# A change to a kernel

A Trainium2 kernel in raw Bass. Each change is traced through the code before it is run; then its result is given, and at the end why.

## The inputs

From the reference program:

~~~python
D_MODEL = 1024
BATCH = 1
SEQ = 1024
DEPTH = 2
CTX_LEN = 256
GRID_W = 64
HEAD_DIM = 64
A_Q_HEADS = 8
A_KV_HEADS = 2
A_GROUP = A_Q_HEADS // A_KV_HEADS
WINDOW = 128
ATTN_BLOCK = 128
ROPE_BASE = 10000.0
GLA_HEADS = 4
GLA_DK = 64
GLA_DV = 128
GLA_RANK = 16
GLA_TAU = 16.0
GLA_CHUNK = 64
A_Q_W = A_Q_HEADS * HEAD_DIM
A_KV_W = A_KV_HEADS * HEAD_DIM
GLA_K_W = GLA_HEADS * GLA_DK
GLA_V_W = GLA_HEADS * GLA_DV
EVEN_SPLITS = (A_Q_W, A_KV_W, A_KV_W, GLA_K_W, GLA_K_W, GLA_V_W, GLA_V_W, 2 * GLA_RANK)
EVEN_IN = sum(EVEN_SPLITS)
MIX_W = A_Q_W + GLA_V_W
CONV_W = 3
N_GROUPS = 4
EXPERTS_PER_GROUP = 8
N_EXPERTS = N_GROUPS * EXPERTS_PER_GROUP
TOP_K = 2
D_EXPERT = 512
MOE_BLOCK = 128
N_EVEN = (DEPTH + 1) // 2
N_ODD = DEPTH // 2
DEEPNORM_ALPHA = (2.0 * DEPTH) ** 0.25
DEEPNORM_BETA = (8.0 * DEPTH) ** -0.25
LN_EPS = 1e-5
RMS_EPS = 1e-6
kernel_name = 'hybrid_dit_swa_gla_shortconv_hmoe'
_drawn_inputs = setup_inputs
def setup_inputs(seed: int = 0) -> dict:
    key = jax.random.key(seed)
    ks = jax.random.split(key, 25)
    D = D_MODEL
    def nrm(k, shape, s):
        return jax.random.normal(k, shape, jnp.float32) * s
    return {
        'x': nrm(ks[0], (BATCH, SEQ, D), 1.0),
        'c': nrm(ks[1], (BATCH, D), 1.0),
        'ctx': nrm(ks[2], (BATCH, CTX_LEN, D), 1.0),
        'c_ctx': nrm(ks[3], (D,), 1.0),
        'w_in_even': nrm(ks[4], (N_EVEN, D, EVEN_IN), D ** -0.5),
        'w_out_even': nrm(ks[5], (N_EVEN, MIX_W, D), MIX_W ** -0.5 * DEEPNORM_BETA),
        'attn_sink': nrm(ks[6], (N_EVEN, A_Q_HEADS), 1.0),
        'gla_wa2': nrm(ks[7], (N_EVEN, 2, GLA_RANK, GLA_K_W), GLA_RANK ** -0.5),
        'gla_ba': nrm(ks[8], (N_EVEN, 2, GLA_K_W), 0.1),
        'gla_norm_w': 1.0 + nrm(ks[9], (N_EVEN, GLA_V_W), 0.02),
        'w_in_odd': nrm(ks[10], (N_ODD, D, 3 * D), D ** -0.5),
        'conv_w': nrm(ks[11], (N_ODD, CONV_W, D), CONV_W ** -0.5),
        'conv_b': nrm(ks[12], (N_ODD, D), 0.02),
        'w_out_odd': nrm(ks[13], (N_ODD, D, D), D ** -0.5 * DEEPNORM_BETA),
        'ada_w': nrm(ks[14], (DEPTH, D, 6 * D), 0.5 * D ** -0.5),
        'ada_b': nrm(ks[15], (DEPTH, 6 * D), 0.02),
        'ln_w': 1.0 + nrm(ks[16], (DEPTH, 2, D), 0.02),
        'ln_b': nrm(ks[17], (DEPTH, 2, D), 0.02),
        'router_wg': nrm(ks[18], (DEPTH, D, N_GROUPS), D ** -0.5),
        'router_bg': nrm(ks[19], (DEPTH, N_GROUPS), 0.01),
        'router_we': nrm(ks[20], (DEPTH, D, N_EXPERTS), D ** -0.5),
        'router_be': nrm(ks[21], (DEPTH, N_EXPERTS), 0.01),
        'moe_w1': nrm(ks[22], (DEPTH, N_EXPERTS, D, D_EXPERT), D ** -0.5),
        'moe_w3': nrm(ks[23], (DEPTH, N_EXPERTS, D, D_EXPERT), D ** -0.5),
        'moe_w2': nrm(ks[24], (DEPTH, N_EXPERTS, D_EXPERT, D), D_EXPERT ** -0.5 * DEEPNORM_BETA),
    }
def setup_inputs(seed=0):
    import zlib
    import numpy as np
    out = dict(_drawn_inputs(seed))
    spreads = {}
    factors = {'ctx': 7.578,
     'c_ctx': 4.34,
     'attn_sink': 64.0,
     'gla_wa2': 6.463,
     'gla_ba': 8.0,
     'gla_norm_w': 64.0,
     'conv_b': 21.867,
     'ada_b': 3.816,
     'router_bg': 58.212,
     'router_be': 56.04}
    for name, (base, spread) in spreads.items():
        noise = np.random.default_rng([zlib.crc32(name.encode()), seed]).standard_normal(out[name].shape)
        drawn = base * np.exp(spread * noise) if base else spread * noise
        out[name] = __import__('jax').numpy.asarray(drawn.astype(out[name].dtype))
    for name, factor in factors.items():
        out[name] = (out[name] * factor).astype(out[name].dtype)
    return out
~~~

## The kernel

This version passes the check below. Parts that the changes do not touch are left out, as marked.

~~~python
from contextlib import ExitStack
import numpy as np
import concourse.bass as bass
from concourse import mybir
D, SEQ, CTX, DEPTH = 1024, 1024, 256, 2
P = 128
NT, NTC = SEQ // P, (SEQ + CTX) // P
KC = D // P
EVEN_IN = 2336
Q0, K0, V0, GQ0, GK0, GV0, R0, G0 = 0, 512, 640, 768, 1024, 1280, 1792, 2304
HEADS, HD = 8, 64
GH, DV = 4, 128
NE, NG, DE = 32, 4, 512
# ... lines 14 to 53 left out
ALPHA = (2.0 * DEPTH) ** 0.25
# ... lines 55 to 104 left out
def program(nc, T, out):
    f32, i32 = mybir.dt.float32, mybir.dt.int32
    ALU, ACT, AX = mybir.AluOpType, mybir.ActivationFunctionType, mybir.AxisListType
    MUL, ADD, SUB, MAX, MIN = ALU.mult, ALU.add, ALU.subtract, ALU.max, ALU.min
    ctx = ExitStack()
    with ctx:
        sems = {}
        def S(name):
            if name not in sems:
                sems[name] = ctx.enter_context(nc.semaphore(name))
            return sems[name]
        def sb(name, shape, dt=f32):
            return ctx.enter_context(nc.sbuf_tensor(name, shape, dt))
# ... lines 118 to 125 left out
            def wait(self):
                self.eng.wait_ge(self.sem, self.n)
        bigA = sb("bigA", [P, 24576])
# ... lines 129 to 131 left out
        gate = sb("gate", [P, 2, D])
        lnwb = sb("lnwb", [P, 2 * D])
        lnw, lnb = lnwb[:, 0:D], lnwb[:, D:]
# ... lines 135 to 139 left out
        ints = sb("ints", [P, 226], i32)
        banks = [ctx.enter_context(nc.psum_tensor(f"bank{b}", [P, 1024], f32)) for b in range(4)]
        def bank(b, n=1):
            return banks[b // 2][:, (b % 2) * 512:(b % 2 + n) * 512]
        def cc(name):
            lo, hi = C_AT[name]
            return cst[:, lo:hi]
        ident = cc("ident")
        def at(big, off, *shape):
            n = int(np.prod(shape))
            v = big[:, off:off + n]
            if len(shape) == 1:
                return v
            names = "abcd"[:len(shape)]
            return v.rearrange(f"p ({' '.join(names)}) -> p {' '.join(names)}", **dict(zip(names[1:], shape[1:])))
        def wide(ap, shape):
            return ap.to_broadcast(shape)
        smoff = [0]
        def col(n):
            smoff[0] += n
            assert smoff[0] <= 512
            return small[:, smoff[0] - n:smoff[0]]
        craw = col(16).rearrange("p (s k) -> p s k", s=2)
        condx = col(16).rearrange("p (s k) -> p s k", s=2)
        modc = col(32).rearrange("p (m k s) -> p m k s", m=2, k=KC)
        modx = col(80).rearrange("p (r k) -> p r k", k=KC)
        biasc = col(96).rearrange("p (l m k) -> p l m k", l=2, k=KC)
        sink, nsink = col(8), col(8)
        nmin, rsum, rden = (col(6).rearrange("p (j g) -> p j g", j=3) for _ in range(3))
        dlx = col(16).rearrange("p (j s r c) -> p j s r c", j=2, s=2, r=2)
        ms = col(32)
        rms = col(32)
        bn6 = col(24).rearrange("p (j s) -> p j s", j=2)
# ... lines 173 to 178 stand in the diff
        gidx = ints[:, 100:102]
        sidx = ints[:, 102:104]
# ... lines 181 to 184 left out
        h_dram = [nc.dram_tensor(f"h_rows{l}", [SEQ, D], f32, kind="Internal").ap() for l in range(DEPTH)]
        y_dram = [nc.dram_tensor(f"y_rows{l}", [ROWS, D], f32, kind="Internal").ap() for l in range(DEPTH)]
        proj = at(bigA, 0, NTC, EVEN_IN)
# ... lines 188 to 200 left out
        hh = at(bigC, 0, NT, D)
# ... lines 202 to 207 left out
        prT = at(bigB, 4096, 2, 2, 640)
        unit_p = at(bigB, 6656, 2, 2, P)
# ... lines 210 to 216 stand in the diff
        w2_at = [w.rearrange("p (k n) -> p k n", k=DE // P // 2) for w in wslot]
        w13_over = [at(bigA, 4096 * n, KC, 512) for n in range(2)]
        w2_over = at(bigA, 8192, DE // P, D)
        xg = at(bigB, 0, 2, D)
        xT = at(bigB, 2048, 2, KC, P)
        yo = at(bigB, 4096, 2, D)
# ... lines 223 to 225 left out
        rbias = at(bigB, 8480, NG + NE)
# ... lines 227 to 232 left out
        zt1 = at(bigA, 16384, 2, D)
# ... lines 234 to 246 left out
        u1T = at(bigB, 0, KC, SEQ)
# ... lines 248 to 293 left out
        def mod_of(l, sub, s=0):
            if l == 0 and sub == 0:
# ... lines 296 to 301 stand in the diff
        def _(sp):
            def load(dst, src, name, **how):
                sp.dma_start(dst, src, **how).then_inc(S(name), 16)
            def x_tile(t):
                if t >= 3:
                    sp.wait_ge(S("u_T"), t - 2)
                src = T["x"][0, t * P:(t + 1) * P, :] if t < NT else T["ctx"][0, (t - NT) * P:(t - NT + 1) * P, :]
                load(xring[t % 3], src, f"x_in{t % 3}")
            load(craw[:, 0, :], T["c"].rearrange("o (p k) -> (o p) k", k=KC), "cond_in")
            load(craw[:, 1, :], T["c_ctx"].rearrange("(p k) -> p k", k=KC), "cond_in")
            ada_k = [T["ada_w"][l].rearrange("(p k) n -> p k n", k=KC) for l in range(DEPTH)]
# ... lines 313 to 343 left out
            load(cst[:, C_FIRST:], T["const_f"][:, C_FIRST:], "const_in")
            sp.wait_ge(S("wa2_zero"), 1)
            load(wa2x[0:16, 0:256], T["gla_wa2"][0, 0], "wa2_in")
            load(wa2x[16:32, 256:512], T["gla_wa2"][0, 1], "wa2_in")
            load(wa2x[32:33, :], T["gla_ba"][0].rearrange("(o d) n -> o (d n)", o=1), "wa2_in")
            load(sink, T["attn_sink"][0:1, :].to_broadcast([P, HEADS]), "wa2_in")
            for m in range(3):
                load(convp[:, m, :], T["conv_w"][0, m].rearrange("(c p) -> p c", p=P), "wa2_in",
# ... lines 352 to 357 stand in the diff
            for n in range(30, 40):
                ada_part(n)
# ... lines 360 to 362 left out
            load(normw[:, :], T["gla_norm_w"][0:1, :].to_broadcast([P, GH * DV]), "wa2_in")
            def ln_params(l, j):
                load(lnw, T["ln_w"][l, j:j + 1, :].to_broadcast([P, D]), "ln_in")
                load(lnb, T["ln_b"][l, j:j + 1, :].to_broadcast([P, D]), "ln_in")
            w_a = T["w_out_even"][0, 0:512].rearrange("(g r d) n -> g d r n", g=2, d=HD)
# ... lines 368 to 378 left out
            for t in range(NT):
                if t >= 2:
                    sp.wait_ge(S("res"), t - 1)
# ... lines 382 to 386 left out
            for l in range(DEPTH):
                for t in range(NT):
                    sp.wait_ge(S("ln"), 2 * l * NT + t + 1)
                    sp.dma_start(h_dram[l][t * P:(t + 1) * P, :], hh[:, t]).then_inc(S("h_out"), 16)
                ln_params(l, 1)
                for n, (m, h, q) in enumerate(PIECES):
# ... lines 393 to 403 left out
                    src = T[("moe_w1", "moe_w3", "moe_w2")[m]][l].rearrange("e (p h k) n -> p e h (k n)", p=P, h=2)[:, :, h]
                    if q < 2:
                        src = src[:, q, :]
                    else:
                        e = sp.value_load(order[0:1, q:q + 1], min_val=0, max_val=NE - 1)
                        src = src[:, bass.ds(e, 1), :].squeeze(1)
# ... lines 410 to 417 left out
                with sp.Fori(0, OVER // 2) as i:
                    with sp.If(2 * i < n_over):
                        for o in (2 * i, 2 * i + 1):
                            e = sp.value_load(ov[0:1, bass.ds(o, 1)], min_val=0, max_val=NE - 1)
                            for m, name in enumerate(("moe_w1", "moe_w3", "moe_w2")):
                                src = T[name][l].rearrange("e (p k) n -> p e (k n)", p=P)
# ... lines 424 to 440 left out
                if l == DEPTH - 1:
                    for t in range(NT):
                        sp.wait_ge(S("ln"), (2 * l + 1) * NT + t + 1)
                        sp.dma_start(out[0, t * P:(t + 1) * P, :], hh[:, t]).then_inc(S("out_done"), 16)
                    sp.wait_ge(S("out_done"), 16 * NT)
                    return
                sp.wait_ge(S("ln"), 2 * NT)
# ... lines 448 to 462 left out
        def _(pe):
            mm, tp = nc.tensor.matmul, nc.tensor.transpose
# ... lines 465 to 522 left out
            def side(t):
# ... lines 524 to 531 left out
                if t < NT:
                    pe.wait_ge(S("rope"), t + 1)
                    for r in range(4):
                        for g in range(2):
                            mm(bank(b)[HD * g:HD * g + HD, r * P:(r + 1) * P],
# ... lines 537 to 539 left out
                        tp(bank(b + 1)[:, (2 + r) * P:(3 + r) * P], proj[:, t, GQ0 + r * P:GQ0 + (r + 1) * P], ident)
# ... lines 541 to 547 stand in the diff
                pe.wait_ge(S("k_ev"), NTC)
                if lo:
                    pe.wait_ge(S("gate_d"), lo)
                for n in range(lo, hi):
                    mm(bank(3 + n - lo), lowT[0:33, gate_order[n], :], wa2x[:, :], start=True, stop=True)\
# ... lines 553 to 584 left out
            def probs_T(p, g):
# ... lines 586 to 592 left out
                for k, t in keys:
                    dst = bank(1)[:, P + k * P:2 * P + k * P] if k < 3 else bank(3)[:, P + (k - 3) * P:2 * P + (k - 3) * P]
# ... lines 595 to 702 left out
            for slot in range(SLOTS_ALL):
# ... lines 704 to 710 left out
                    values(slot - 3)
# ... lines 712 to 718 stand in the diff
                    pe.wait_ge(S("tile_d"), n)
                transposes(hh[:, t], 6).then_inc(S("tile_T"), 1)
            def logits(l, t):
# ... lines 722 to 737 stand in the diff
                if t >= 2:
                    pe.wait_ge(S("res"), NT + t - 1)
                for n in range(2):
# ... lines 741 to 751 stand in the diff
                    pe.wait_ge(S("mix_a"), t)
# ... lines 753 to 755 left out
            def mixed_product(t):
                def half(k0, lhs):
                    for n in range(2):
# ... lines 759 to 765 stand in the diff
                    pe.wait_ge(S("pt_a"), 2 * PAIRS)
                    pe.wait_ge(S("pt_d"), 2 * PAIRS)
                else:
                    if t >= 2:
                        pe.wait_ge(S("res"), t - 1)
                half(0, proj[:, t, 0:512].rearrange("p (k i) -> p k i", k=4))
# ... lines 772 to 774 left out
                    pe.wait_ge(S("wout_g"), 16)
# ... lines 776 to 789 stand in the diff
                rank = bank(2)[:, 0:NT * NE]
                mm(rank, cc("strict"), chosen, start=True, stop=False, skip_group_check=True)
                for t in range(NT - 1):
                    src = chosen[:, t * NE:(t + 1) * NE].unsqueeze(1)
                    mm(rank[:, (t + 1) * NE:].rearrange("p (t e) -> p t e", e=NE), cc("ones"),
                       wide(src, [P, NT - 1 - t, NE]), start=False, stop=(t == NT - 2), skip_group_check=True)
                for t in range(NT):
                    last = mm(bank(3)[:, 0:NE], cc("ones"), chosen[:, t * NE:(t + 1) * NE], start=(t == 0),
# ... lines 798 to 873 left out
            def conv_chunk(i, j):
                c = 2 * i + j
                pe.wait_ge(S(f"wc_in{j}"), 48 * (i + 1))
                for half in range(2):
                    pe.wait_ge(S("conv_a"), 2 * c + half + 1)
                    pe.wait_ge(S("conv_d"), 2 * c + half + 1)
# ... lines 880 to 884 left out
            def combined(l, t):
# ... lines 886 to 888 left out
                if t >= 2:
                    pe.wait_ge(S("nrm"), NT * (2 * l + 1) + t - 1)
                for n in range(2):
                    cols_n = slice(n * 512, (n + 1) * 512)
                    dst = bank(4 + 2 * (t % 2) + n)
                    mm(dst, alpha_i[:, :], hback[:, t % 2, cols_n], start=True, stop=False)
                    for k in range(2):
# ... lines 896 to 902 stand in the diff
                if t >= 2:
                    pe.wait_ge(S("tile_a"), n - 1)
                    pe.wait_ge(S("tile_d"), n - 1)
                transposes(hh[:, t], 2 * (t % 2)).then_inc(S("tile_T"), 1)
            moe(0)
            gate_rows(2, diag1[:, 0], 0)
# ... lines 909 to 917 stand in the diff
            with pe.Fori(0, KC // 2) as i:
                for j in range(2):
                    conv_chunk(i, j)
            pe.wait_ge(S("z_ok"), KC + 2)
# ... lines 922 to 928 stand in the diff
                combined(1, t)
        @block.scalar
        def _(act):
            A = Steps(act, "act_step")
            go = nc.scalar.activation
            def modulated(dst, b, mod, done, k0=0, k1=4):
                shift, scale = mod
                for k in range(k0, k1):
                    last = go(dst[:, k, :], bank(b + k // 4)[:, (k % 4) * P:(k % 4 + 1) * P], ACT.Identity,
                              bias=shift[:, k:k + 1], scale=scale[:, k:k + 1])
                last.then_inc(S(done), 1)
            def gate_row(n, j, b):
                act.wait_ge(S("gate_rows"), n + 1)
                dst = gate[:, j, :].rearrange("p (q k) -> p k q", k=KC)
# ... lines 943 to 946 left out
            go(condx, craw, ACT.Exp, scale=-1.0).then_inc(S("cond_a"), 1)
            act.wait_ge(S("ada_mm"), 1)
            go(mrow, bank(0), ACT.Copy).then_inc(S("cond_a"), 1)
            act.wait_ge(S("cond_ok"), 2)
            def u_tile(t):
                act.wait_ge(S("u_T"), t + 1)
                dst, mod = uT[:, :, t * P:(t + 1) * P], mod_of(0, 0, int(t >= NT))
# ... lines 954 to 958 left out
            for n, (g, t) in enumerate(units):
                if by_act(n):
                    lo, w = unit_cols(g, t)
                    act.wait_ge(S("proj_mm"), n + 1)
                    go(proj[:, t, lo:lo + w], bank(n % 3)[:, 0:w], ACT.Copy).then_inc(S("proj_a"), 1)
# ... lines 964 to 968 left out
                if 0 <= n - side_from < NT:
                    t = n - side_from
                    act.wait_ge(S("side_T"), t + 1)
                    go(proj[:, t, 0:512], bank(4 + 2 * (t % 2)), ACT.Copy).then_inc(S("q_ev"), 1)
                if n == last_unit[3]:
                    for t in range(NT):
# ... lines 975 to 977 left out
                        go(r_gate, r_gate, ACT.Silu).then_inc(S("r_silu"), 1)
                if n in lots:
# ... lines 980 to 989 left out
                    for home in homes:
                        go(home, home, ACT.Ln, bias=1.0).then_inc(S("gate_ln"), 1)
# ... lines 992 to 998 left out
            def probs_out(p, g):
# ... lines 1000 to 1003 left out
                go(prT[:, p % 2, g, lo:384], bank(1)[:, P + lo:512], ACT.Copy).then_inc(S("pt_a"), 1)
            def decays(n, lat):
# ... lines 1006 to 1017 left out
                go(exp_rest[:, :, :].rearrange("p s k -> p (s k)"), bank(6), ACT.Exp).then_inc(S("g_rest"), 1)
            for slot in range(SLOTS_ALL):
# ... lines 1020 to 1025 left out
                if 3 <= slot < PAIRS + 3 and (slot - 3) % 4 == 3:
                    n = (slot - 3) // 4
                    act.wait_ge(S("pv_mm"), slot - 2)
                    go(proj[:, n, 0:512], bank(4), ACT.Copy).then_inc(S("o_ev"), 1)
# ... lines 1030 to 1033 left out
                elif 0 <= m < NT // 2 and stage == 3:
                    act.wait_ge(S("g_o"), m + 1)
                    for u in range(2):
                        for s in range(2):
                            last = go(mixG[gla_tiles(m)[s]].rearrange("p (r u v) -> p u r v", r=2, u=2)[:, u],
                                      bank((5, 7)[u])[:, s * 256:(s + 1) * 256].rearrange("p (r v) -> p r v", r=2), ACT.Copy)
                    last.then_inc(S("g_oe_a"), 1)
                if 2 <= slot < PAIRS + 2:
# ... lines 1042 to 1053 stand in the diff
                act.wait_ge(S("route_d"), 2 * l + 2)
                go(rc8[6], rc8[5], ACT.Exp).then_inc(S("route_a"), 1)
                def rows_T(b, j):
                    act.wait_ge(S(f"x_T{l}"), b + 1)
                    modulated(xT[:, j], 2, mod_of(l, 1), f"xT_ev{l}")
                def silu(b):
                    act.wait_ge(S(f"h_mm{l}"), 4 * b + 2)
                    go(sg, bank(0), ACT.Silu).then_inc(S(f"silu_a{l}"), 1)
                def gated(b):
                    act.wait_ge(S(f"g_T{l}"), b + 1)
                    go(gT[:, 0:2, :].rearrange("p k i -> p (k i)"), bank(4)[:, 0:256], ACT.Copy).then_inc(S(f"gT_ev{l}"), 1)
                rows_T(0, 0)
                for b in range(NB):
# ... lines 1067 to 1071 left out
                    rows_T(b + 1, (b + 1) % 2)
                gated(NB - 1)
                def block_of(i, j):
# ... lines 1075 to 1077 left out
                    rows_T(b + 1, 1 - j)
                    gated(b)
# ... lines 1080 to 1115 stand in the diff
                for j in range(2):
                    c = 2 * i + j
                    for half in range(2):
                        act.wait_ge(S("conv_mm"), 2 * c + half + 1)
                        if half == 0:
                            act.wait_ge(S("z_ok"), c + 1)
# ... lines 1122 to 1131 stand in the diff
                combined(1, t)
        @block.vector
        def _(dve):
# ... lines 1135 to 1140 left out
            def modulated(dst, b, mod, done):
                shift, scale = mod
                for k in range(4, KC):
                    last = v.tensor_scalar(dst[:, k, :], bank(b + 1)[:, (k - 4) * P:(k - 3) * P],
                                           scale[:, k:k + 1], shift[:, k:k + 1], MUL, ADD)
                last.then_inc(S(done), 1)
# ... lines 1147 to 1172 left out
            for r in range(10):
                for n in range(4):
                    dve.wait_ge(S(f"ada_in{n}"), 16 * (r + 2))
                    for k in range(2 * n, 2 * n + 2):
                        part = ada_ring[n][:, k % 2, :]
# ... lines 1178 to 1196 left out
            def rotate(t):
# ... lines 1198 to 1212 left out
                v.tensor_tensor(x2, tmp[2], tmp[3], ADD).then_inc(S("rope"), 1)
# ... lines 1214 to 1238 left out
            def score_max(p, g):
# ... lines 1240 to 1244 left out
                v.tensor_tensor_reduce(out=sc[:, p % 3, g, lo:hi], in0=banks[g][:, lo:hi], in1=cc("mask")[:, lo:hi],
                                       scale=-HD ** -0.5, scalar=nsink[:, 4 * g + r:4 * g + r + 1], op0=ADD, op1=MIN,
# ... lines 1247 to 1256 left out
            def carry(n, f, b):
# ... lines 1258 to 1262 left out
                src, dst = 2 * q + f, (2 * q + 1, 2 * (1 - q))[f]
# ... lines 1264 to 1285 left out
            def gla_sum(m):
                dve.wait_ge(S("g_o"), m + 1)
                dve.wait_ge(S("g_oe_a"), NT // 2)
                for u in range(2):
                    for s in range(2):
                        dst = mixG[gla_tiles(m)[s]].rearrange("p (r u v) -> p u r v", r=2, u=2)[:, u]
                        last = v.tensor_tensor(dst, dst, bank((5, 7)[u])[:, s * 256:(s + 1) * 256]
                                               .rearrange("p (r v) -> p r v", r=2), ADD)
                last.then_inc(S("g_oe_d"), 1)
                dve.wait_ge(S("g_oe_d"), m - 3)
                for t in gla_tiles(m):
                    for h in range(GH):
                        o = mixG[t][:, h * DV:(h + 1) * DV]
                        last = v.tensor_tensor_reduce(out=gates_log[t][:, h * DV:(h + 1) * DV], in0=o, in1=o, scale=1.0, scalar=0.0, op0=MUL, op1=ADD,
# ... lines 1300 to 1306 stand in the diff
            dve.wait_ge(S("nsink"), 1)
            for slot in range(SLOTS_ALL):
# ... lines 1309 to 1337 left out
            for t in range(NT):
                for h in range(GH):
                    o = mixG[t][:, h * DV:(h + 1) * DV]
# ... lines 1341 to 1354 stand in the diff
                V(v.reciprocal(rs[:, j:j + 1], sd[:, j:j + 1]))
                V.wait()
                v.scalar_tensor_tensor(nm[:, j:j + 1], mv[:, j, 0:1], -1.0, rs[:, j:j + 1], MUL, MUL)\
# ... lines 1358 to 1370 stand in the diff
                V(v.tensor_copy(logit, bank(5)[:, 0:288].rearrange("p (t n) -> p t n", t=NT)))
                V.wait()
                lg, le = logit[:, :, 0:NG], logit[:, :, NG:]
                def first_max(x, best, rank, n, eq, key, kmax, hot):
                    w = wide(best.unsqueeze(2), [P, NT, n])
                    V(v.tensor_tensor(eq, x, w, ALU.is_equal))
                    V.wait()
                    V(v.tensor_tensor(key, eq, wide(cc(rank).unsqueeze(1), [P, NT, n]), MUL))
# ... lines 1379 to 1386 left out
                v.tensor_tensor(rs8[0], lg, wide(gmax.unsqueeze(2), [P, NT, NG]), SUB).then_inc(S("route_d"), 1)
# ... lines 1388 to 1443 left out
                v.tensor_copy(order[0:1, :], off[0:1]).then_inc(S("routed"), 1)
# ... lines 1445 to 1457 left out
                V(v.tensor_tensor_scan(incl, cc("ones")[:, 0:NE], nb, 0.0, MUL, ADD))
# ... lines 1459 to 1496 left out
                V(v.scalar_tensor_tensor(row_f[1], bank(1)[:, 0:TABLE], -1.0, row_f[0], ADD, ADD))
# ... lines 1498 to 1500 left out
                v.tensor_scalar(tok, rows_of, 1, None, ALU.arith_shift_right).then_inc(S("routed"), 1)
                V(v.tensor_tensor(rov[0:1], wide(incl[0:1, :].unsqueeze(1), [1, OVER + 1, NE]),
                                  wide(cc("iota")[0:1, 0:OVER + 1].unsqueeze(2), [1, OVER + 1, NE]), ALU.is_le))
                V.wait()
                V(red(off[0:1, 0:OVER + 1], rov[0:1], AX.X, ADD))
                V.wait()
                V(v.tensor_scalar(off[0:1, 0:OVER + 1], off[0:1, 0:OVER + 1], float(NE - 1), None, MIN))
                V.wait()
                v.tensor_copy(ov[0:1, 0:OVER + 1], off[0:1, 0:OVER + 1])
                v.tensor_copy(ov[0:1, OVER + 1:OVER + 2], incl[0:1, NE - 1:NE]).then_inc(S("routed"), 1)
                def rows_T(b, j):
                    dve.wait_ge(S(f"x_T{l}"), b + 1)
                    modulated(xT[:, j], 2, mod_of(l, 1), f"xT_ev{l}")
# ... lines 1514 to 1540 left out
                def block_of(i, j):
                    b = 2 * i + j
                    gate_up(b)
                    rows_T(b + 1, 1 - j)
# ... lines 1545 to 1550 left out
                if l == 0:
                    gate_diag(diag1[:, 0], 4 + 2)
# ... lines 1553 to 1592 stand in the diff
            V.wait()
            v.sem_inc(S("conv_d"), 2)
            v.sem_inc(S("z_ok"), 2)
            with dve.Fori(0, KC // 2) as i:
                for j in range(2):
                    c = 2 * i + j
                    for half in range(2):
                        dve.wait_ge(S("conv_a"), 2 * c + half + 3)
                        v.tensor_tensor(conv_in[:, j, 1 + half * 512:513 + half * 512], bank(3 * half + 2),
                                        conv_u[:, half], MUL).then_inc(S("conv_d"), 1)
# ... lines 1603 to 1607 left out
                    v.scalar_tensor_tensor(conv_y, conv_in[:, j, 1:SEQ + 1], par(1), conv_y, MUL, ADD).then_inc(S("taps"), 1)
                    dve.wait_ge(S("taps"), 3 * c + 2)
                    v.scalar_tensor_tensor(conv_y, conv_in[:, j, 2:SEQ + 2], par(2), conv_y, MUL, ADD).then_inc(S("taps"), 1)
# ... lines 1611 to 1622 stand in the diff
                combined(1, t)
                affine(1, t)
        @block.gpsimd
        def _(pool):
# ... lines 1627 to 1633 stand in the diff
                pool.tensor_tensor(r_gate, r_gate, normw[:, :], MUL).then_inc(S("r_norm"), 1)
# ... lines 1635 to 1671 left out
            for slot in range(SLOTS_ALL):
# ... lines 1673 to 1677 left out
                if m < 0 and stage in (0, 2):
# ... lines 1679 to 1692 stand in the diff
                def gather(j, rows):
# ... lines 1694 to 1717 left out
                def block_of(i, j):
# ... lines 1719 to 1730 left out
                    pool.wait_ge(S(f"y_over{l}"), 16 * (b + 1 - NB))
# ... lines 1732 to 1741 stand in the diff
        "conv_w", "conv_b", "w_out_odd", "ada_w", "ada_b", "ln_w", "ln_b", "router_wg", "router_bg", "router_we",
        "router_be", "moe_w1", "moe_w3", "moe_w2"]
def kernel(**inputs):
# ... lines 1745 to 1747 left out
    arrays, T = {}, {}
    tables = {"const_f": constants(), "const_i": row_numbers(), "const_t": np.full((TABLE * P, 1), ROWS, np.int32)}
    for name in _INS + list(tables):
        a = np.ascontiguousarray(inputs[name] if name in inputs else tables[name])
        arrays[f"in_{name}"] = a
        T[name] = nc.dram_tensor(f"in_{name}", a.shape, mybir.dt.from_np(a.dtype), kind="ExternalInput").ap()
# ... lines 1754 to 1757 left out
~~~

## The check

Each version is built for the chip and then run in the instruction-level simulator with its race detector on. The run must end, and the outputs must be finite and agree with the reference within bounds. A version can fail by a data race, a semaphore race, a deadlock, NaN or inf, wrong values, a read of memory that it has not written, or a refusal by the build. The simulator fills memory that was never written with NaN and refuses most reads of bytes that still belong to an earlier tile.

## Change 1, to the kernel above

~~~diff
--- before.py
+++ after.py
@@ -173,6 +173,7 @@
         mv = col(4).rearrange("p (j s) -> p j s", j=2)
         sd, rs, nm = (col(2) for _ in range(3))
         wts = col(16).rearrange("p (k t) -> p k t", k=2)
+        lncol = col(48).rearrange("p (n i k) -> p n i k", n=3, i=2)
         convp = col(32).rearrange("p (m c) -> p m c", m=4)
         epsc = col(2)
         tok, rows_of = ints[:, 0:TABLE], ints[:, TABLE:2 * TABLE]
@@ -210,7 +211,6 @@
         wout = at(bigB, 0, KC, D)
         zt0, xin = proj[:, 0:2, 768:1792], proj[:, 2:4, 768:1792]
         mixT = proj[:, 4, 768:1792].rearrange("p (j k i) -> p j k i", j=2, k=4)
-        zt = at(bigA, 10240, 2, D)
         hT = [proj[:, 8:10, 768:1792].rearrange("p j (k i) -> p j k i", k=KC), at(bigA, 22528, 2, KC, P)]
         wslot = [bigA[:, 2048 * n:2048 * (n + 1)] for n in range(12)] + [bigC[:, 2048 * n:2048 * (n + 1)] for n in range(4)]
         w13_at = [w.rearrange("p (k n) -> p k n", k=KC // 2) for w in wslot]
@@ -296,6 +296,8 @@
                 return modc[:, 0, :, s], modc[:, 1, :, s]
             r = 6 * l + 3 * sub - 2
             return modx[:, r], modx[:, r + 1]
+        def normed_mod(i):
+            return lncol[:, i, 1], lncol[:, i, 0]
         def cols(ap, n=KC):
             return ap.rearrange("p (q k) -> p k q", k=n)
         @block.sync
@@ -352,6 +354,9 @@
                      allow_slow_non_contiguous=True)
             load(convp[:, 3, :], T["conv_b"][0].rearrange("(c p) -> p c", p=P), "wa2_in",
                      allow_slow_non_contiguous=True)
+            for i, name in enumerate(("ln_w", "ln_b")):
+                load(lncol[:, 0:2, i], T[name][0].rearrange("j (p k) -> p j k", k=KC), "wa2_in")
+                load(lncol[:, 2, i], T[name][1, 0].rearrange("(p k) -> p k", k=KC), "wa2_in")
             for n in range(2 * NTC - 2, 30):
                 ada_part(n)
             w_in(2)
@@ -541,7 +546,7 @@
                 tp(bank(b + 1)[:, 0:P], proj[:, t, K0:K0 + P], ident)
                 tp(bank(b + 1)[0:32, P:2 * P], proj[:, t, G0:G0 + 32], ident).then_inc(S("side_T"), 1)
             def decay_gates(lo, hi):
-                pe.wait_ge(S("wa2_in"), 144)
+                pe.wait_ge(S("wa2_in"), 208)
                 pe.wait_ge(S("r_norm"), 1)
                 pe.wait_ge(S("sum_ev"), 20)
                 pe.wait_ge(S("q_ev"), NT)
@@ -712,7 +717,7 @@
                 if 2 <= slot < PAIRS + 2:
                     probs_T(slot - 2, 1)
             def rows_T(l, t):
-                pe.wait_ge(S("ln"), 2 * l * NT + t + 1)
+                pe.wait_ge(S("nrm"), 2 * l * NT + t + 1)
                 n = l * (2 * NT) + t
                 if t:
                     pe.wait_ge(S("tile_a"), n)
@@ -722,16 +727,15 @@
                 if t == 0:
                     pe.wait_ge(S("wr_in"), l * 64 + 64)
                 n = l * (2 * NT) + t
+                dst = bank(5)[:, t * 36:(t + 1) * 36]
+                mm(dst, cc("ones")[0:1, :], rbias[0:1, :], start=True, stop=False)
                 pe.wait_ge(S("tile_a"), n + 1)
                 pe.wait_ge(S("tile_d"), n + 1)
-                dst = bank(5)[:, t * 36:(t + 1) * 36]
-                mm(dst, cc("ones")[0:1, :], rbias[0:1, :], start=True, stop=False)
                 for k in range(KC):
                     last = mm(dst, hT[l][:, t % 2, k, :], wr[:, k, :], start=False, stop=(k == KC - 1))
                 if t == NT - 1:
                     last.then_inc(S("route_mm"), 1)
             def last_rows(l):
-                logits(l, NT - 2)
                 rows_T(l, NT - 1)
                 logits(l, NT - 1)
             def odd_product(t):
@@ -741,11 +745,11 @@
                     for k in range(KC):
                         last = mm(bank(2 * (t % 2) + n), zT[:, k, t * P:(t + 1) * P], wout1[:, k, n * 512:(n + 1) * 512],
                                   start=(k == 0), stop=(k == KC - 1))
-                    if n == 0 and t >= 2:
-                        rows_T(1, t - 2)
-                last.then_inc(S("out_mm"), 1)
-                if t >= 2:
-                    logits(1, t - 2)
+                    last.then_inc(S("out_mm"), 1)
+                    if n == 0 and t:
+                        rows_T(1, t - 1)
+                if t:
+                    logits(1, t - 1)
             def mixed_T(t):
                 pe.wait_ge(S("mix_d"), t + 1)
                 if t:
@@ -759,7 +763,8 @@
                         for k in range(4):
                             last = mm(bank(2 * (t % 2) + n), lhs[:, k, :], wout[:, k0 + k, n * 512:(n + 1) * 512],
                                       start=(k0 + k == 0), stop=(k0 + k == KC - 1), skip_group_check=True)
-                    return last
+                        if k0:
+                            last.then_inc(S("out_mm"), 1)
                 if t == 0:
                     pe.wait_ge(S("o_ev"), NT)
                     pe.wait_ge(S("wout_in"), 32)
@@ -776,14 +781,13 @@
                 if t + 1 < NT:
                     mixed_T(t + 1)
                 pe.wait_ge(S("mix_a"), t + 1)
-                if t >= 2:
-                    rows_T(0, t - 2)
-                half(4, mixT[:, t % 2]).then_inc(S("out_mm"), 1)
-                if t >= 2:
-                    logits(0, t - 2)
+                if t:
+                    rows_T(0, t - 1)
+                half(4, mixT[:, t % 2])
+                if t:
+                    logits(0, t - 1)
             for t in range(NT):
                 mixed_product(t)
-            rows_T(0, NT - 2)
             last_rows(0)
             def moe(l):
                 pe.wait_ge(S("routed"), 4 * l + 1)
@@ -896,7 +900,7 @@
                         last = mm(dst, share[:, k, t, :], pair[:, t % 2, k, cols_n], start=False, stop=(k == 1))
                 last.then_inc(S("comb"), 1)
             def stream_T(t):
-                pe.wait_ge(S("ln"), NT + t + 1)
+                pe.wait_ge(S("nrm"), NT + t + 1)
                 n = NT + t
                 if t == 0:
                     pe.wait_ge(S("gate_ev"), 4)
@@ -909,9 +913,8 @@
             gate_rows(3, diag1[:, 1], 2)
             for t in range(NT):
                 combined(0, t)
-                if t >= 2:
-                    stream_T(t - 2)
-            stream_T(NT - 2)
+                if t:
+                    stream_T(t - 1)
             stream_T(NT - 1)
             pe.wait_ge(S("tile_a"), 2 * NT)
             pe.wait_ge(S("tile_d"), 2 * NT)
@@ -922,7 +925,6 @@
             pe.wait_ge(S("wout_in"), 48)
             for t in range(NT):
                 odd_product(t)
-            rows_T(1, NT - 2)
             last_rows(1)
             moe(1)
             for t in range(NT):
@@ -1042,12 +1044,12 @@
                     probs_out(slot - 2, 1)
             act.wait_ge(S("ms_ok"), NT // 2)
             go(rms, ms, ACT.Sqrt, bias=epsc[:, 1:2], scale=1.0 / DV).then_inc(S("rms_a"), 1)
-            def ln(norm, t, z, src=None):
+            def ln(norm, t, src):
                 j, n = t % 2, NT * norm + t
                 act.wait_ge(S("var"), n + 1)
                 go(sd[:, j:j + 1], mv[:, j, 1:2], ACT.Sqrt, bias=epsc[:, 0:1]).then_inc(S("sd"), 1)
                 act.wait_ge(S("nmr"), n + 1)
-                go(z[:, j], z[:, j] if src is None else src, ACT.Identity, bias=nm[:, j:j + 1], scale=rs[:, j:j + 1]).then_inc(S("nrm"), 1)
+                go(hh[:, t], src, ACT.Identity, bias=nm[:, j:j + 1], scale=rs[:, j:j + 1]).then_inc(S("nrm"), 1)
             def moe(l):
                 act.wait_ge(S("route_d"), 2 * l + 1)
                 go(rs8[1], rs8[0], ACT.Exp).then_inc(S("route_a"), 1)
@@ -1080,36 +1082,32 @@
                 run_over(act, l, block_of)
             def router_rows(l, t):
                 act.wait_ge(S("tile_T"), 2 * NT * l + t + 1)
-                modulated(hT[l][:, t % 2], 6, mod_of(l, 1), "tile_a")
+                modulated(hT[l][:, t % 2], 6, normed_mod(2 * l), "tile_a")
             def mixed_T(t):
                 act.wait_ge(S("mix_T"), t + 1)
                 if t >= 2:
-                    act.wait_ge(S("out_mm"), t - 1)
+                    act.wait_ge(S("out_mm"), 2 * t - 2)
                 go(mixT[:, t % 2].rearrange("p k i -> p (k i)"), bank(4), ACT.Copy).then_inc(S("mix_a"), 1)
             mixed_T(0)
             for t in range(NT):
                 if t + 1 < NT:
                     mixed_T(t + 1)
-                if t >= 2:
-                    router_rows(0, t - 2)
-                ln(0, t, zt0)
-            router_rows(0, NT - 2)
+                if t:
+                    router_rows(0, t - 1)
+                ln(0, t, zt0[:, t % 2])
             router_rows(0, NT - 1)
             moe(0)
             def combined(l, t):
-                if t >= 2:
-                    act.wait_ge(S("ln"), (2 * l + 1) * NT + t - 1)
-                ln(2 * l + 1, t, zt, banks[2 + t % 2][:, :])
+                ln(2 * l + 1, t, banks[2 + t % 2][:, :])
             def stream_T(t):
                 act.wait_ge(S("tile_T"), NT + t + 1)
-                modulated(u1T[:, :, t * P:(t + 1) * P], 2 * (t % 2), mod_of(1, 0), "tile_a")
+                modulated(u1T[:, :, t * P:(t + 1) * P], 2 * (t % 2), normed_mod(1), "tile_a")
             gate_row(2, 0, 0)
             gate_row(3, 1, 2)
             for t in range(NT):
                 combined(0, t)
-                if t >= 2:
-                    stream_T(t - 2)
-            stream_T(NT - 2)
+                if t:
+                    stream_T(t - 1)
             stream_T(NT - 1)
             act.sem_inc(S("conv_a"), 2)
             with act.Fori(0, KC // 2) as i:
@@ -1122,10 +1120,9 @@
                         go(conv_u[:, half], bank(3 * half + 1), ACT.Copy)
                         go(conv_b2[:, j, half * 512:(half + 1) * 512], bank(3 * half), ACT.Copy).then_inc(S("conv_a"), 1)
             for t in range(NT):
-                if t >= 2:
-                    router_rows(1, t - 2)
-                ln(2, t, zt1)
-            router_rows(1, NT - 2)
+                if t:
+                    router_rows(1, t - 1)
+                ln(2, t, zt1[:, t % 2])
             router_rows(1, NT - 1)
             moe(1)
             for t in range(NT):
@@ -1300,7 +1297,7 @@
                                                       accum_out=ms[:, t * GH + h:t * GH + h + 1])
                 last.then_inc(S("ms_ok"), 1)
             v.tensor_scalar(alpha_i[:, :], ident, ALPHA, None, MUL)
-            dve.wait_ge(S("wa2_in"), 144)
+            dve.wait_ge(S("wa2_in"), 208)
             v.tensor_scalar(nsink, sink, -1.0, None, MUL).then_inc(S("nsink"), 1)
             dve.wait_ge(S("proj_a"), n_act)
             dve.wait_ge(S("proj_d"), n_dve)
@@ -1341,14 +1338,21 @@
                     last = v.scalar_tensor_tensor(o, o, rms[:, t * GH + h:t * GH + h + 1],
                                                   proj[:, t, R0 + h * DV:R0 + (h + 1) * DV], MUL, MUL)
                 last.then_inc(S("mix_d"), 1)
-            def ln_stats(norm, t, z):
-                j = t % 2
+            for i, (l, sub) in enumerate(((0, 1), (1, 0), (1, 1))):
+                shift, scale = mod_of(l, sub)
+                V(v.tensor_tensor(lncol[:, i], lncol[:, i], wide(scale.unsqueeze(1), [P, 2, KC]), MUL))
+                V.wait()
+                V(v.tensor_tensor(lncol[:, i, 1], lncol[:, i, 1], shift, ADD))
+            V.wait()
+            def half_stats(z, n):
+                last = v.bn_stats(bn6[:, 0, 6 * n:6 * n + 6], z[:, n * 512:(n + 1) * 512])
+                if n:
+                    V(last)
+            def ln_stats(norm, t):
                 if t >= 2:
                     dve.wait_ge(S("nrm"), NT * norm + t - 1)
-                v.bn_stats(bn6[:, 0, 0:6], z[:, 0:512])
-                V(v.bn_stats(bn6[:, 0, 6:12], z[:, 512:1024]))
-                V.wait()
-                v.bn_aggr(mv[:, j, :], bn6[:, 0, :]).then_inc(S("var"), 1)
+                V.wait()
+                v.bn_aggr(mv[:, t % 2, :], bn6[:, 0, :]).then_inc(S("var"), 1)
             def ln_scale(norm, t):
                 j = t % 2
                 dve.wait_ge(S("sd"), NT * norm + t + 1)
@@ -1358,13 +1362,21 @@
                     .then_inc(S("nmr"), 1)
             def residual(l, t, z, x):
                 j = t % 2
-                dve.wait_ge(S("out_mm"), l * NT + t + 1)
                 if t >= 2:
-                    dve.wait_ge(S("ln"), 2 * l * NT + t - 1)
-                V(v.tensor_tensor(z[:, j], banks[j][:, :], gate[:, 0, :], MUL))
-                V.wait()
-                v.scalar_tensor_tensor(z[:, j], x, ALPHA, z[:, j], MUL, ADD).then_inc(S("res"), 1)
-                dve.wait_ge(S("res"), l * NT + t + 1)
+                    dve.wait_ge(S("nrm"), 2 * l * NT + t - 1)
+                for n in range(2):
+                    part = slice(n * 512, (n + 1) * 512)
+                    dve.wait_ge(S("out_mm"), 2 * (l * NT + t) + n + 1)
+                    V(v.tensor_tensor(z[:, j, part], bank(2 * j + n), gate[:, 0, part], MUL))
+                    V.wait()
+                    last = v.scalar_tensor_tensor(z[:, j, part], x[:, part], ALPHA, z[:, j, part], MUL, ADD)
+                    if n == 0:
+                        V(last)
+                        V.wait()
+                    else:
+                        last.then_inc(S("res"), 1)
+                        dve.wait_ge(S("res"), l * NT + t + 1)
+                    half_stats(z[:, j], n)
             def moe(l):
                 red = v.tensor_reduce
                 dve.wait_ge(S("route_mm"), 3 * l + 1)
@@ -1553,40 +1565,40 @@
                     gate_diag(diag1[:, 1], 4 + 5)
             def combined(l, t):
                 dve.wait_ge(S("comb"), l * NT + t + 1)
-                ln_stats(2 * l + 1, t, banks[2 + t % 2])
+                for n in range(2):
+                    half_stats(banks[2 + t % 2], n)
+                ln_stats(2 * l + 1, t)
                 ln_scale(2 * l + 1, t)
             def affine(l, t):
-                j, n = t % 2, NT * (2 * l + 1) + t
                 if t == 0:
                     dve.wait_ge(S("ln_in"), 32 * (2 * l + 2))
-                dve.wait_ge(S("nrm"), n + 1)
-                V(v.tensor_tensor(zt[:, j], zt[:, j], lnw, MUL))
-                V.wait()
-                v.tensor_tensor(hh[:, t], zt[:, j], lnb, ADD).then_inc(S("ln"), 1)
+                dve.wait_ge(S("nrm"), NT * (2 * l + 1) + t + 1)
+                V(v.tensor_tensor(hh[:, t], hh[:, t], lnw, MUL))
+                V.wait()
+                v.tensor_tensor(hh[:, t], hh[:, t], lnb, ADD).then_inc(S("ln"), 1)
             def router_rows(l, t):
                 dve.wait_ge(S("tile_T"), 2 * NT * l + t + 1)
-                modulated(hT[l][:, t % 2], 6, mod_of(l, 1), "tile_d")
+                modulated(hT[l][:, t % 2], 6, normed_mod(2 * l), "tile_d")
             for t in range(NT):
-                if t >= 2:
-                    router_rows(0, t - 2)
+                if t:
+                    router_rows(0, t - 1)
                 dve.wait_ge(S(f"x_in{t % 2}"), 16 * (t // 2 + 5 - t % 2))
                 residual(0, t, zt0, xin[:, t % 2])
-                ln_stats(0, t, zt0[:, t % 2])
+                ln_stats(0, t)
                 ln_scale(0, t)
-            router_rows(0, NT - 2)
             router_rows(0, NT - 1)
             moe(0)
             def stream_T(t):
                 dve.wait_ge(S("tile_T"), NT + t + 1)
-                modulated(u1T[:, :, t * P:(t + 1) * P], 2 * (t % 2), mod_of(1, 0), "tile_d")
+                modulated(u1T[:, :, t * P:(t + 1) * P], 2 * (t % 2), normed_mod(1), "tile_d")
             for t in range(NT):
                 combined(0, t)
-                if t >= 2:
-                    stream_T(t - 2)
+                if t:
+                    stream_T(t - 1)
+            stream_T(NT - 1)
+            for t in range(NT):
                 affine(0, t)
-            stream_T(NT - 2)
-            stream_T(NT - 1)
-            dve.wait_ge(S("wa2_in"), 144)
+            dve.wait_ge(S("wa2_in"), 208)
             for j in range(2):
                 v.memset(conv_in[:, j, 0:1], 0.0)
                 V(v.memset(conv_in[:, j, SEQ + 1:SEQ + 2], 0.0))
@@ -1611,12 +1623,11 @@
                     dve.wait_ge(S("taps"), 3 * c + 3)
                     v.scalar_tensor_tensor(zT[:, c, :], conv_y, par(3), conv_b2[:, j], ADD, MUL).then_inc(S("z_ok"), 1)
             for t in range(NT):
-                if t >= 2:
-                    router_rows(1, t - 2)
+                if t:
+                    router_rows(1, t - 1)
                 residual(1, t, zt1, hh[:, t])
-                ln_stats(2, t, zt1[:, t % 2])
+                ln_stats(2, t)
                 ln_scale(2, t)
-            router_rows(1, NT - 2)
             router_rows(1, NT - 1)
             moe(1)
             for t in range(NT):
@@ -1627,7 +1638,7 @@
             G = Steps(pool, "pool_step")
             pool.memset(lowT[32:33, :, :], 1.0).then_inc(S("r_norm"), 1)
             pool.wait_ge(S("r_norm"), 1)
-            pool.wait_ge(S("wa2_in"), 144)
+            pool.wait_ge(S("wa2_in"), 208)
             for t in range(NT):
                 pool.wait_ge(S("r_silu"), t + 1)
                 r_gate = proj[:, t, R0:R0 + 512]
@@ -1679,14 +1690,13 @@
                     store(stage // 2, ctx_tiles[stage // 2], slot)
                 elif m >= 0 and stage == 0:
                     store(m + 2, gla_tiles(m), slot)
-            def ln(l, k, t, z):
-                j, n = t % 2, NT * (2 * l + k) + t
+            def ln(l, t):
                 if t == 0:
-                    pool.wait_ge(S("ln_in"), 32 * (2 * l + k + 1))
-                pool.wait_ge(S("nrm"), n + 1)
-                G(pool.tensor_tensor(z[:, j], z[:, j], lnw, MUL))
+                    pool.wait_ge(S("ln_in"), 32 * (2 * l + 1))
+                pool.wait_ge(S("tile_T"), 2 * NT * l + t + 1)
+                G(pool.tensor_tensor(hh[:, t], hh[:, t], lnw, MUL))
                 G.wait()
-                pool.tensor_tensor(hh[:, t], z[:, j], lnb, ADD).then_inc(S("ln"), 1)
+                pool.tensor_tensor(hh[:, t], hh[:, t], lnb, ADD).then_inc(S("ln"), 1)
             def moe(l):
                 pool.wait_ge(S("routed"), 4 * l + 3)
                 pool.wait_ge(S("h_out"), l * 16 * NT + 16 * NT)
@@ -1732,10 +1742,10 @@
                     pool.sem_inc(S(f"over_step{l}"), 1)
                 run_over(pool, l, block_of)
             for t in range(NT):
-                ln(0, 0, t, zt0)
+                ln(0, t)
             moe(0)
             for t in range(NT):
-                ln(1, 0, t, zt1)
+                ln(1, t)
             moe(1)
 GLA_SCALE = 64 ** -0.5
 _INS = ["x", "c", "ctx", "c_ctx", "w_in_even", "w_out_even", "attn_sink", "gla_wa2", "gla_ba", "gla_norm_w", "w_in_odd",
~~~

### Trace

1. Hunks in order.
- `lncol = col(48)` is added to `small`.
- `zt` is removed.
- `normed_mod(i)` returns (`lncol[:, i, 1]`, `lncol[:, i, 0]`).
- SP issues four more loads into `lncol` on `wa2_in`, and four waits go from 144 to 208.
- PE `rows_T` and `stream_T` wait on `nrm` in place of `ln`.
- In `logits` the bias matmul into bank 5 moves above the `tile_a`/`tile_d` waits.
- The lag goes from t-2 to t-1 on PE, ACT and DVE.
- `out_mm` is incremented twice per tile.
- ACT `ln` writes `hh[:, t]`, `mixed_T` waits for `out_mm >= 2t-2`, and `combined` loses its `ln` wait.
- DVE folds the modulation into `lncol`, gains `half_stats`, and splits `residual` into halves waiting on `nrm`.
- DVE `affine` works in place on `hh`, and `affine(0, ·)` moves behind all `stream_T`.
- Pool `ln` works in place on `hh` behind `tile_T`.

2. Space in `small`. The printed columns are 16+16+32+80+96+16+18+16+32+32+24 = 378, then 4+6+16+48+32+2 = 108. The total is 486, under 512. Any further `col` calls would be in lines left out.

3. `wa2_in`. The old count is 3 `wa2x` + `sink` + 4 `convp` + `normw` = 9 loads, 144. Four more give 13 × 16 = 208, the full count on all four engines. `lncol[:, 0:2, i]` is [128, 2, 8] against `j (p k) -> p j k`. All 48 columns are written, and DVE waits for 208 before the fold.

4. Fold. (n·w + b)·scale + shift = n·(w·scale) + (b·scale + shift), which the two instructions compute. Index 0 is `ln[0,0]` with `mod_of(0,1)`, index 1 is `ln[0,1]` with `mod_of(1,0)`, index 2 is `ln[1,0]` with `mod_of(1,1)`. These match `normed_mod(2*l)` and `normed_mod(1)`. The `(p k)` layout equals that of `craw` and `ada_k`. ACT reads `lncol` after `tile_T`, which follows `nrm`, `nmr` and so the `V.wait()` that ends the fold. The writer of `modx` is left out.

5. `out_mm`. In `mixed_product` only `half(4, …)` increments, once per n, so tile t gives 2t+1 and 2t+2. `residual` waits for 2(l·8+t)+n+1: 1 and 2 at t=0, 15 and 16 at t=7, 17 to 32 in layer 1. `mixed_T(t)` waits for 2t-2, the end of tile t-2, the last reader of `mixT[:, t % 2]`. With k0=4, bank 2j is complete after n=0 while PE goes on in bank 2j+1, a different bank.

6. Deadlock with lag 1? PE at t=1 runs `mixed_T(2)`, waits for `mix_a >= 2`, then `rows_T(0,0)` needs `nrm >= 1`. ACT gives that in `ln(0,0)`, behind `mixed_T(1)` only, and DVE needs `out_mm` 1 and 2 from t=0. At t=1 ACT's `mixed_T(2)` needs `mix_T >= 3` and `out_mm >= 2`, both issued before `rows_T(0,0)`. DVE's `router_rows(0,0)` waits for `tile_T >= 1`, then `residual(0,1)` needs `half(4)` of t=1, which is next on PE. `half(0)` at t=2 needs `res >= 1`. In `odd_product(1)`, `rows_T(1,0)` needs `nrm >= 17`, which depends only on tile 0. No cycle forms.

7. Bias matmul in bank 5. Does it collide with a reader? `logit` is read after `route_mm`, at t=7. Each `start=True` clears the bank's bits but not its data, as the Trainium skill states under "PSUM — Partial Sum Buffer". Earlier column groups are already complete. The first one, `logits(0,0)`, follows `rows_T(0,0)` and its `nrm >= 1` wait. That lies behind DVE's `gla_sum` reads of banks 5 and 7 through DVE's later `V.wait()` calls. In layer 1, `z_ok >= KC + 2` precedes it.

8. Pool `ln` in place. `tile_T >= 16l+t+1` marks the end of the transposes that read `hh[:, t]`, which waited for ACT's write through `nrm`. The counts are 1–8 for layer 0 rows, 9–16 for stream, 17–24 for layer 1 rows. The reuse of `z[:, j]` is covered by `nrm >= 2lNT+t-1`, since ACT is now its last reader. In layer 1, `residual` reads x = `hh[:, t]`, written by `affine(0,t)` many DVE waits earlier. ACT overwrites it after `nmr`, which follows `res`.

9. `affine(0,t)` rewrites `hh[:, t]` after DVE's wait `tile_T >= 16` in `stream_T(7)`, so all eight PE reads are over. SP's `sp.wait_ge(S("ln"), 2 * NT)` still comes at the sixteenth increment. Pool gives 1–8, DVE 9–16, Pool 17–24, DVE 25–32, separated by the MoE phases. Does conv depend on the later `affine`? DVE's `sem_inc(conv_d)` comes after it in program order, and `affine` needs `ln_in >= 64`, issued before the expert loads, and `nrm`, which DVE's wait `tile_T >= 16` already implies.

10. ACT `combined` now writes `hh[:, t]` directly from PSUM. `hh` is `bigC[0:8192]`, which also holds `wslot[12:16]`. Those are read by PE's expert matmuls. ACT's write follows `nmr`, `comb` and PE's `combined`, which come after `moe` in PE's in-order matmul stream. The earlier DVE write had the same chain, and the `h_out` DMA read precedes Pool's gathers. The first write, at norm 0, now needs `nmr >= 1` instead of `nrm >= 1`, one link earlier in the same chain. What else `bigC` holds is left out.

11. `stream_T` banks. PE writes banks 2(t%2) and 2(t%2)+1 after `gate_ev >= 4` at t=0, and after `tile_a`/`tile_d >= n-1` for t ≥ 2. At t=1, banks 2–3 follow t=0's wait. `combined` uses banks 4–7 behind `nrm >= …+t-1`. On ACT, `ln(t)` reads `banks[2 + t % 2]` after DVE's stats through `var`.

12. `bn6`. `half_stats` for tile t+1 overwrites `bn6[:, 0, 0:6]`, which `bn_aggr` of tile t read. Between them `ln_scale` waits for `sd`, which follows `var`. The n=0 `bn_stats` has no increment; the n=1 one does, and `V.wait()` precedes `bn_aggr`, as before on the in-order DVE queue. In `residual` each `bn_stats` follows a wait on the write of its half.

13. `sd`, `rs`, `nm` slots. DVE rewrites `rs[j]` and `nm[j]` after `nrm >= n-1` in `ln_stats`. The removed ACT wait guarded only `zt`, which is gone.

14. `hT` reuse. ACT writes `hT[:, t % 2]` after `tile_T >= t+1`. In `mixed_product(t+1)` that transpose follows `logits(t-1)` and `logits(t-2)`, so the readers of the slot have completed in matmul order. `last_rows` runs `rows_T(7)` after `logits(6)`. Banks 6–7 are rewritten behind `tile_a`/`tile_d >= n`. At t=0 in layer 1, the conv phase uses banks 0–5 only.

15. `lnw`/`lnb` reload. `ln_params(l, 1)` follows SP's waits for `ln >= 2lNT+8`. The layer 1 load sits after `ln >= 16`, so the moved `affine(0,·)` has finished reading. The exact place of that load is left out.

16. Weighing. Counts, layouts and lags agree, and no printed access is left unordered. The riskiest new accesses are the in-place writes to `hh`, closed by `pool.wait_ge(S("tile_T"), 2 * NT * l + t + 1)` and by DVE's `tile_T >= 16` before `affine(0, ·)`. The remaining risk is a race through aliases or `modx` ordering in omitted lines. The forecast is a pass.

Verdict before the run: it passes the check (chance of passing: 70 in 100).

### Result

The version failed with a data race.

~~~text
RaceCondition: Single-core race (core 0)
WRITE(ints) without proper synchronization with prior op READ(ints) which is Pool_sequencer instruction #379, but this WRITE is only synchronized with Pool_sequencer instructions through #377.
Prior Instruction I-19509 :  PL TensorLoad wait:S[routed]>=4 out=[R[Pool_tmp_load_ints_19508]] in=[dt.int32@ints_set+129:[[226, 1], [1, 1]]] 
Current Instruction I-18428 : DVE TensorCopy out=[dt.int32@ints_set+129:[[226, 1], [1, 1]]] in=[dt.float32@bigB_set+6591:[[10240, 1], [1, 1]]]  update:S[routed]++1
~~~

## Trying a fix

The message sets Pool's earlier read of `ints` column 129, with its wait `routed` >= 4, against a DVE copy that increments `routed`. The copy's source and increment fit `v.tensor_copy(ov[0:1, OVER + 1:OVER + 2], ...)`; the read is likely layer 0's load of `n_over`, the write layer 1's. Pool is ordered only through #377, the load is #379. Formerly PE's `rows_T(1, t)` waited for `ln`, which Pool's `ln` increments after `moe(0)`, and DVE followed by `route_mm`. The change's `pe.wait_ge(S("nrm"), 2 * l * NT + t + 1)` takes that link to Pool away. A repair can order DVE's routing after Pool's row norms. One wait at the head of DVE's `moe` covers every routing table and keeps the early transposes; `stream_T` needs none, its `ln` came from DVE.

~~~diff
--- before.py
+++ after.py
@@ -1381,4 +1381,5 @@
                 red = v.tensor_reduce
                 dve.wait_ge(S("route_mm"), 3 * l + 1)
+                dve.wait_ge(S("ln"), (2 * l + 1) * NT)
                 V(v.tensor_copy(logit, bank(5)[:, 0:288].rearrange("p (t n) -> p t n", t=NT)))
                 V.wait()
~~~

The wait asks for 8 in layer 0 and 24 in layer 1. Pool supplies 1 to 8 and 17 to 24, the latter after its layer 0 loads. Pool's `ln` needs `tile_T` and `ln_in`, neither of which depends on routing, so no cycle appears. DVE's own increments 9 to 16 and 25 to 32 follow the respective waits. A later race in layer 1, hidden by this stop, remains possible, but a pass is more likely. Chance of passing: 85 in 100.

The patched version passed the check.

The run confirms that a wait for `ln` at the head of DVE's `moe` closes the race; the patched version was not run on a chip. That the read is layer 0's load of `n_over` was a guess at left-out lines. "neither of which depends on routing" fails across layers: `tile_T` 17 to 24 follow layer 0's routing. The patch cures, but adds order: 17 suffices for Pool's `moe(0)`, while 24, and 8 in layer 0, give up overlap of routing with Pool's norms.

## Why change 1 failed

The rule comes from the message: the write must be ordered after Pool's load itself, and order through #377 stops short of it. In the original kernel a second wait also protected the copy: `residual` waited for `S("ln") >= 2 * l * NT + t - 1`, which is 17 at l=1, t=2.

The Trainium skill, "Trainium Architecture — The Big Picture", states that engines synchronize only through semaphores, so the gap exists on a chip too. Harm would need Pool to stall there until DVE reaches the `ov` copies of layer 1 (not run).

The trace in hindsight. Step 8 closed the replaced wait with "The reuse of `z[:, j]` is covered by `nrm >= 2lNT+t-1`, since ACT is now its last reader." That holds for `z`, but it assumed the `ln` wait guarded nothing else. Step 9 held the deciding fact, "Pool 17–24", without asking who still waited for those increments. In the printed code after the change only SP does.

No step visited the routing tables that `moe(l)` rewrites per layer (`ov`, `order`, `tok`), although `run_over(pool, l, block_of)` is printed. The load itself is left out. Step 16's "no printed access is left unordered" is false: the `ov` copy is printed. The patched version gives DVE a wait on `ln` again.

Two smaller slips did not bear on the result. Step 3 puts the count 208 "on all four engines", but the four waits stand on three engines (PE, DVE twice, Pool). Step 9's "separated by the MoE phases" fails between DVE's 9–16 and Pool's 17–24, where the conv phase lies. The sums 486 and 208 and the `out_mm` and `tile_T` counts recount correctly.

To carry over. When a wait moves to a semaphore that a different engine increments, list everything the old producer did before its increment, and check each buffer among these that the waiting engine, or an engine ordered after it, later touches, such as per-layer routing tables, for a remaining path from that producer's reads and writes.
